# A change to a kernel

A Trainium2 kernel in raw Bass. Each change is traced through the code before it is run; then its result is given, and at the end why.

## The inputs

From the reference program:

~~~python
D_MODEL = 1024
BATCH = 1
SEQ = 256
DEPTH = 2
N_A_LAYERS = DEPTH // 2
N_B_LAYERS = DEPTH - N_A_LAYERS
DN_ALPHA = (2 * DEPTH) ** 0.25
DN_BETA = (8 * DEPTH) ** -0.25
LN_EPS = 1e-5
SSM_EXPAND = 2
SSM_D_INNER = SSM_EXPAND * D_MODEL
SSM_HEAD_DIM = 64
SSM_HEADS = SSM_D_INNER // SSM_HEAD_DIM
SSM_GROUPS = 4
SSM_STATE = 128
SSM_CONV = 4
SSM_CHUNK = 128
SSM_CONV_DIM = SSM_D_INNER + 2 * SSM_GROUPS * SSM_STATE
SSM_IN_DIM = SSM_D_INNER + SSM_CONV_DIM + SSM_HEADS
ATTN_HEAD_DIM = 64
ATTN_GROUPS = ((128, 1, 6), (512, 4, 5), (2048, 16, 5))
ATTN_HEADS = sum(g[2] for g in ATTN_GROUPS)
ATTN_WIDTH = ATTN_HEADS * ATTN_HEAD_DIM
ATTN_BLOCK = 128
N_BUCKETS = 32
MAX_DISTANCE = 2048
MOE_GROUPS = 4
MOE_EXPERTS_PER_GROUP = 8
MOE_TOP_K = 2
MOE_D_FF = 512
kernel_name = 'yoco_ssd_dilated_attn_hmoe'
~~~

The reference program's inputs, by name, type and shape:

~~~text
x: float32 [1, 256, 1024]
ssm_in_w: float32 [1, 1024, 5152]
ssm_conv_w: float32 [1, 4, 3072]
ssm_conv_b: float32 [1, 3072]
ssm_dt_bias: float32 [1, 32]
ssm_a_log: float32 [1, 32]
ssm_d: float32 [1, 32]
ssm_norm_w: float32 [1, 2048]
ssm_out_w: float32 [1, 2048, 1024]
kv_w: float32 [1024, 2048]
attn_q_w: float32 [1, 1024, 1024]
attn_o_w: float32 [1, 1024, 1024]
rel_bias: float32 [32, 16]
moe_group_w: float32 [2, 1024, 4]
moe_group_b: float32 [2, 4]
moe_expert_w: float32 [2, 4, 1024, 8]
moe_expert_b: float32 [2, 4, 8]
moe_gate_w: float32 [2, 4, 8, 1024, 512]
moe_up_w: float32 [2, 4, 8, 1024, 512]
moe_down_w: float32 [2, 4, 8, 512, 1024]
ln_g: float32 [2, 2, 1024]
ln_b: float32 [2, 2, 1024]
~~~

## The kernel

This version passes the check below. Parts that the changes do not touch are left out, as marked.

~~~python
import numpy as np
import concourse.bass as bass
from concourse import mybir
from contextlib import ExitStack
F32 = mybir.dt.float32
F32R = mybir.dt.float32r
ALU = mybir.AluOpType
ACT = mybir.ActivationFunctionType
AX = mybir.AxisListType
P = 128
D = 1024
S = 256
TB = S // P
KD = D // P
# ... lines 15 to 21 left out
E = 32
# ... lines 23 to 25 left out
NITEM = 44
assert CAND == P and NITEM >= E + (2 * S - E) // CAP + 5
RING = 6
SLOT = 4096
# ... lines 30 to 40 left out
C_ID, C_TRI, C_STRI, C_ONE, C_IOTA = 136, 264, 392, 520, 648
# ... lines 42 to 45 left out
C_LNB = C_LNG + 4 * KD
C_EXP = C_LNB + 4 * KD
C_THR = C_EXP + 1
C_K = C_THR + 1
C_END = C_K + 1
R_DTB, R_AL, R_DS, R_RB = 0, 32, 64, 96
R_END = R_RB + 2 * RC
def program(nc, x, xT, consts, rows, in_w, out_w, kv_w, q_w, o_w, bias_pack, gate_w, up_w, down_w,
            ln_g, ln_b, out):
    ctx = ExitStack()
    with ctx:
        def sem(name):
            return ctx.enter_context(nc.semaphore(name))
        arena_words = 28400
        with nc.sbuf_tensor("split_ring", [P, RING, SLOT], F32R) as split_ring:
            pass
        ring = ctx.enter_context(nc.sbuf_tensor("ring", [P, RING, SLOT], F32))
        with nc.sbuf_tensor("split_arena", [P, arena_words], F32R) as split_arena:
# ... lines 64 to 66 left out
        bank = [ctx.enter_context(nc.psum_tensor(f"bank{i}", [P, 512], F32)) for i in range(8)]
# ... lines 68 to 73 left out
        cst = take(C_END)
# ... lines 75 to 84 left out
        ones = cst[:, C_ONE:C_ONE + P]
# ... lines 86 to 121 left out
        hidT = take(512).rearrange("p (k c) -> p k c", k=4)
        selc = take(TB * P).rearrange("p (t c) -> p t c", t=TB)
        slot_gate = take(2)
# ... lines 125 to 134 left out
        tablesT = take(2 * TB * P)
        is_item = take(NITEM)
# ... lines 137 to 139 left out
        selT = split_arena[:, selT_at:selT_at + S]
        y_high = split_arena[:, yhigh_at:yhigh_at + D]
        y_low = split_arena[:, ylow_at:ylow_at + D]
# ... lines 143 to 148 left out
        v = take(TB * D).rearrange("p (t d) -> p t d", t=TB)
        osb = take(TB * D).rearrange("p (t d) -> p t d", t=TB)
# ... lines 151 to 162 left out
        small = ctx.enter_context(nc.sbuf_tensor("small", [P, 2, NITEM + 1], mybir.dt.int32))
        idx = ctx.enter_context(nc.sbuf_tensor("idx", [P, 32], mybir.dt.uint32))
        first = ctx.enter_context(nc.sbuf_tensor("first", [P, 2, 2], mybir.dt.int32))
        dec_flat = dec.rearrange("p c r i -> p (c r i)")
# ... lines 167 to 172 stand in the diff
        ln_in = sem("ln_in")
        dve_c, act_c, pool_c = sem("dve_c"), sem("act_c"), sem("pool_c")
        dt_mm, dt_a, dt_b, dt_c, dt_dve, acs_mm, dt_ready = (sem(n) for n in (
            "dt_mm", "dt_a", "dt_b", "dt_c", "dt_dve", "acs_mm", "dt_ready"))
        x_split = sem("x_split")
        w_high, w_low_p, w_low_v = sem("w_high"), sem("w_low_p"), sem("w_low_v")
        ch_mm, ch_seed, ch_conv, ch_silu = sem("ch_mm"), sem("ch_seed"), sem("ch_conv"), sem("ch_silu")
        cb_mm, cb_ready, btok_mm, btok_ready = sem("cb_mm"), sem("cb_ready"), sem("btok_mm"), sem("btok_ready")
        xt_mm, xt_ready = sem("xt_mm"), sem("xt_ready")
        dec_mm, dec_sub, dec_exp, dec_ready = sem("dec_mm"), sem("dec_sub"), sem("dec_exp"), sem("dec_ready")
        z_mm, z_ready, xw_ready, xd_ready = sem("z_mm"), sem("z_ready"), sem("xw_ready"), sem("xd_ready")
        st_mm, st_ready, yd_mm, yo_mm, y_gated, y_sq, y_ready = (sem(n) for n in (
            "st_mm", "st_ready", "yd_mm", "yo_mm", "y_gated", "y_sq", "y_ready"))
        yT_mm, yT_ready, yT_rest = sem("yT_mm"), sem("yT_ready"), sem("yT_rest")
        tb_mm, tb_row, tb_out, tb_in = sem("tb_mm"), sem("tb_row"), sem("tb_out"), sem("tb_in")
        var_ready, rstd_ready = sem("var_ready"), sem("rstd_ready")
        mix_mm = sem("mix_mm")
        h_ready = sem("h_ready")
        h_final = [sem(f"h_final{t}") for t in range(TB)]
        xn_ready = sem("xn_ready")
        hT_mm = sem("hT_mm")
        hT_a, hT_v = sem("hT_a"), sem("hT_v")
        aT_rest = sem("aT_rest")
        out_done = sem("out_done")
        att = {n: sem("att_" + n) for n in (
            "proj", "ev_a", "ev_v", "score", "negmax", "prob", "pt", "ptc", "pv", "oc",
# ... lines 199 to 208 stand in the diff
            n = [0]
            def link(ins):
                n[0] += 1
                ins.then_inc(s, 1)
                eng.wait_ge(s, n[0])
            return link
        def slab(w, i, k):
# ... lines 216 to 221 stand in the diff
        pre += [(J_Z + 2 * i, wide, slab(in_w, 6 + i, KD)) for i in range(4)]
        pre += [(J_OUT + 2 * i, tall, slab(out_w, i, 4)) for i in range(4)]
        mid = [(J_ATT + 2 * i, wide, slab(w, c, KD)) for i, (w, c) in enumerate((
            (kv_w, 0), (q_w, 0), (kv_w, 2), (kv_w, 3), (kv_w, 1), (q_w, 1)))]
        mid += [(J_ATT + 12 + 2 * i, tall, slab(o_w, i, 4)) for i in (0, 1)]
        def unit_buffer(u):
            kind, n = UNITS[u][:2]
            if kind == "V":
                return v[:, n % 2, (n // 2) * 512:(n // 2 + 1) * 512]
            return (kT if kind == "K" else qT)[:, n, :]
        def further_pairs(eng, L):
            return eng.value_load(small[0:1, L, NITEM:NITEM + 1], min_val=3, max_val=NITEM // 2 - 3)
        def first_two(eng, L):
            return [eng.value_load(first[0:1, L, i:i + 1], min_val=0, max_val=E - 1) for i in range(2)]
        def split_low(eng, unit, i, done):
            eng.wait_ge(w_high, i)
            unit.tensor_tensor(w_split[:, i % NSPLIT, 1], wide(J_IN + i // 4)[:, :, (i % 4) * P:(i % 4 + 1) * P],
                               w_split[:, i % NSPLIT, 0], ALU.subtract).then_inc(done, 1)
        @block.sync
        def _(sp):
            sp.dma_start(hT[:, :, :], xT).then_inc(x_in, 16)
            sp.dma_start(wide(0)[:, :, 0:P], slab(in_w, 0, KD)[:, :, 0:P]).then_inc(x_in, 16)
# ... lines 244 to 268 stand in the diff
                    load(j, shape, src)
                else:
                    sp.dma_start(wide(0)[:, :, P:512], slab(in_w, 0, KD)[:, :, P:512]).then_inc(w_full[0], 16)
                    sp.dma_start(cst[:, :], consts).then_inc(c_in, 16)
            pairs0 = load_moe(0, J_MOE0, 0)
            for j, shape, src in mid:
                load(j, shape, src, pairs0)
            load_moe(1, J_MOE1, pairs0)
            for t in range(TB):
                sp.wait_ge(h_final[t], 1)
                sp.dma_start(out[0, t * P:(t + 1) * P, :], h[:, t, :]).then_inc(out_done, 16)
            sp.wait_ge(out_done, 16 * TB)
        def filled(eng, j, pairs=None):
# ... lines 282 to 294 stand in the diff
            n = 16 * ((j + 1) // RING) + 4 * (c + 1)
            eng.wait_ge(w_full[(j + 1) % RING], n if pairs is None else pairs * 16 + n)
            here = slice(c * CH, (c + 1) * CH)
            unit.tensor_tensor(split_ring[:, j % RING, here], ring[:, j % RING, here],
                               split_ring[:, (j + 1) % RING, here], ALU.subtract).then_inc(done, 1)
        def high_low(j, k_tiles):
            return [split_ring[:, jj % RING, :].rearrange("p (k n) -> p k n", k=k_tiles) for jj in (j + 1, j)]
# ... lines 302 to 305 left out
        def token_transposes(pe, src, first_bank, done):
            for k in range(KD):
                for t in range(TB):
                    b = bank[first_bank + k // 2]
                    c = (k % 2) * S + t * P
                    last = nc.tensor.transpose(b[:, c:c + P], src[:, t, k * P:(k + 1) * P], ident)
# ... lines 312 to 314 left out
        def _(pe):
            mm = nc.tensor.matmul
            pe.wait_ge(x_in, 32)
            def channel_tile(i):
# ... lines 319 to 323 left out
                if i == 0:
                    for k in range(KD):
                        last = mm(bank[0][:, 0:S], wide(j)[:, k, 0:P], hT[:, k, :], start=k == 0, stop=k == KD - 1)
                else:
# ... lines 328 to 334 left out
                    for n, (w, a) in enumerate(((high, xT_high), (high, xT_low), (low, xT_high))):
                        for k in range(KD):
                            last = mm(bank[i % 2][:, 0:S], w[:, k, :], a[:, k, :], start=n == 0 and k == 0,
# ... lines 338 to 344 stand in the diff
                    pe.wait_ge(xt_ready, i - 1)
                for t in range(TB):
                    last = nc.tensor.transpose(bank[4 + i % 2][:, t * P:(t + 1) * P],
                                               xcm[:, i % 2, t * P:(t + 1) * P], ident)
                last.then_inc(xt_mm, 1)
            for i in range(8):
                channel_tile(i)
                if i == 1:
                    pe.wait_ge(c_in, 16)
                    for t in range(TB):
                        for k in range(KD):
                            last = mm(bank[6][:, t * NH:(t + 1) * NH], hT[:, k, t * P:(t + 1) * P],
                                      cst[:, C_DTW + k * NH:C_DTW + (k + 1) * NH], start=k == 0, stop=k == KD - 1)
                    last.then_inc(dt_mm, 1)
                    for L in range(2):
                        for k in range(KD):
                            c, b = C_RW + (L * KD + k) * RC, C_LNB + 2 * L * KD + k
                            mm(bank[7][:, 400 + L * RC:400 + (L + 1) * RC], cst[:, b:b + 1].to_broadcast([P, P]),
                               cst[:, c:c + RC], start=k == 0, stop=k == KD - 1)
                    pe.wait_ge(b_in, 16)
                    mm(bank[7][0:AH, 0:384], bp[:, 768:768 + AH], bp[:, 0:384], start=True,
# ... lines 366 to 368 left out
            for t in range(TB):
                mm(bank[7][:, t * NH:(t + 1) * NH], tri, dts[:, 2, t, :], start=True, stop=True)
            mm(bank[7][:, 64:64 + NH], ones, dts[:, 2, 0, :], start=True, stop=True).then_inc(acs_mm, 1)
# ... lines 372 to 397 left out
            def z_tile(g, t):
# ... lines 399 to 403 left out
                for k in range(KD):
                    if k % 2 == 0:
                        pe.wait_ge(piece_low, 4 * g + k // 2 + 1)
                    for n, (a, w) in enumerate(((xT_high, w_high_), (xT_low, w_high_), (xT_high, w_low_))):
                        mm(bank[2 + t][:, :], a[:, k, t * P:(t + 1) * P], w[:, k, :], start=k == 0 and n == 0,
# ... lines 409 to 414 left out
            for g in range(G):
# ... lines 416 to 419 left out
                for c in range(TB):
                    for r in range(HG):
                        b = bank[4 + 2 * c + r // 4]
                        a = dts[:, 2, c, g * HG + r:g * HG + r + 1]
                        last = mm(b[:, (r % 4) * P:(r % 4 + 1) * P], a.to_broadcast([P, P]), tri,
                                  start=True, stop=True)
                last.then_inc(dec_mm, 1)
                z_tile(g, 1)
# ... lines 428 to 434 stand in the diff
                if g:
                    y_transposes(g - 1, 6)
                pe.wait_ge(dec_ready, g + 1)
                for c in range(TB):
                    for r in range(HG):
                        last = mm(bank[c][:, r * HD:(r + 1) * HD], dec[:, c, r, :],
# ... lines 441 to 444 left out
                mm(bank[3][:, :], bcT[:, G + g, P:2 * P], stT[:, :], start=True, stop=True).then_inc(yo_mm, 1)
            pe.wait_ge(yT_rest, 12)
            def out_block(i, tiles, halves=(0, 1)):
# ... lines 448 to 452 left out
                for t in tiles:
                    for n, (a, w) in enumerate(((yT_high, w_high_), (yT_high, w_low_), (yT_low, w_high_))):
                        for c in halves:
                            last = mm(bank[4 + 2 * t + c][:, :], a[:, i, t * P:(t + 1) * P],
                                      w[:, i % 4, c * 512:(c + 1) * 512], start=i == 0 and n == 0,
                                      stop=i == 15 and n == 2, skip_group_check=True)
                return last
            for i in range(8):
                out_block(i, range(TB))
                if i % 4 == 3:
                    pe.drain().then_inc(w_used, 2)
            y_transposes(3, 0)
            for i in range(8, 12):
                out_block(i, (0,))
            pe.wait_ge(yT_rest, 16)
            def last_blocks(t):
                for c in range(2):
# ... lines 470 to 474 left out
            def router_logits(L, t):
                first_bank = t_bank(2 * L) + 2 * t
                for half in range(2):
                    if t == 0:
                        pe.wait_ge(hT_a, 5 * L + half + 1)
                    else:
                        pe.wait_ge(hT_v if half else hT_a, 3 * L + 1 if half else 5 * L + 3)
                    for k in range(4 * half, 4 * half + 4):
                        c = C_RW + (L * KD + k) * RC
                        last = mm(bank[logit_bank(L)][:, t * RC:(t + 1) * RC], hT[:, k, t * P:(t + 1) * P], cst[:, c:c + RC],
                                  start=k == 0, stop=k == KD - 1)
                last.then_inc(moe[L]["logit"], 1)
# ... lines 487 to 490 left out
                    last = nc.tensor.transpose(b[:, (k % 4) * P:(k % 4 + 1) * P], h[:, t, k * P:(k + 1) * P], ident)
                    if k % 4 == 3:
                        last.then_inc(hT_mm, 1)
            last_blocks(0)
            for i in range(8, 12):
                last = out_block(i, (1,))
            last.then_inc(w_used, 2)
            turn_normed(0, 0)
            last_blocks(1)
            pe.drain().then_inc(w_used, 2)
            def keep_clock(n, b):
                for _ in range(n):
                    mm(bank[b][:, :], ident, cst[:, C_RW:C_RW + 512], start=True, stop=True)
            def normed():
                for t in range(TB):
                    pe.wait_ge(xn_ready, TB + t + 1)
# ... lines 507 to 511 left out
            def gather(m, half, wait):
                pe.wait_ge(m["sel"], wait)
                for k in range(4):
                    for t in range(TB):
                        d = (4 * half + k) * P
# ... lines 517 to 538 stand in the diff
                for t in range(TB):
                    nc.tensor.transpose(bank[7][:, t * P:(t + 1) * P], selc[:, t, :], ident)
                for t in range(TB):
                    last = mm(bank[7][:, S:S + 1], selg[:, t, :], ones[:, 0:1], start=t == 0, stop=t == TB - 1)
                last.then_inc(m["slot_turned"], 1)
                if following:
# ... lines 545 to 548 left out
                last.then_inc(m["hid_turned"], 1)
                if following:
                    gather(m, 1, q + 2)
                pe.wait_ge(m["hidT"], q + 1)
                def combine(c):
                    if c == 0:
                        pe.wait_ge(m["selT"], q + 1)
                    pe.wait_ge(m["y_high"], q * 2 + (c + 1))
                    pe.wait_ge(m["y_low"], q * 2 + (c + 1))
                    cc = slice(c * 512, (c + 1) * 512)
                    for t, _, b in COMBINE[2 * c:2 * c + 2]:
                        mm(bank[b][:, :], selT[:, t * P:(t + 1) * P], y_high[:, cc], start=True, stop=False)
                        mm(bank[b][:, :], selT[:, t * P:(t + 1) * P], y_low[:, cc], start=False,
                           stop=True).then_inc(m["comb"], 1)
                for c in range(2):
                    for k in range(4):
# ... lines 565 to 584 stand in the diff
                pe.wait_ge(m["mask"], L + 1)
                mask = rt[:, 0:TB * E].rearrange("p (t e) -> p t e", t=TB)
                b = bank[4]
                mm(b[:, 0:E], stri, mask[:, 0, :], start=True, stop=True)
                mm(b[:, E:2 * E], stri, mask[:, 1, :], start=True, stop=False)
                mm(b[:, E:2 * E], ones, mask[:, 0, :], start=False, stop=True)
                for i in range(NBLK):
                    for t in range(TB):
                        last = mm(b[i * E:(i + 1) * E, 2 * E:2 * E + 1], mask[:, t, :], ones[:, 0:1],
                                  start=t == 0, stop=t == TB - 1)
                last.then_inc(m["rank"], 1)
                pe.wait_ge(h_ready, L * 2 + 1)
                gather(m, 0, 1)
                pe.wait_ge(m["active"], L + 1)
                active = rt[:, 380:381]
                mm(bank[5][:, 0:1], stri, active, start=True, stop=True).then_inc(m["place"], 1)
                gather(m, 1, 1)
                pe.wait_ge(m["table"], L + 1)
                for a in range(2):
                    for t in range(TB):
# ... lines 605 to 623 stand in the diff
            turn_normed(0, 1)
            router_logits(0, 1)
            pairs0 = experts(0, J_MOE0, None)
            normed()
            def project(u):
                kind, n, j, first, last_use = UNITS[u]
# ... lines 630 to 632 left out
                for n3, (w, a) in enumerate(((w_high_, aT_high), (w_low_, aT_high), (w_high_, aT_low))):
                    if u == 0 and n3 == 2:
                        pe.wait_ge(aT_rest, 4)
                    for k in range(KD):
                        if first and n3 == 0 and k % 2 == 0:
# ... lines 638 to 641 left out
                        if kind == "V":
                            last = mm(bank[u % 2][:, :], a[:, k, (n % 2) * P:(n % 2 + 1) * P], w[:, k, :], **ends)
                        else:
# ... lines 645 to 651 stand in the diff
            def scores(n):
                projected(UNIT_OF_HEADS[n // 2])
                if n >= 2:
                    pe.wait_ge(att["prob"], n - 1)
                b, r, k = bank[4 + n % 2], HD * (n % 2), n // 2
                mm(b[:, 0:P], qT[r:r + HD, k, 0:P], kT[r:r + HD, k, 0:P], start=True, stop=True)
                mm(b[:, P:P + S], qT[r:r + HD, k, P:S], kT[r:r + HD, k, :], start=True,
# ... lines 659 to 667 left out
            def values(n):
# ... lines 669 to 673 left out
                mm(b[:, c:c + HD], pT[:, n % 2, 0:P], v[:, 0, n2:n2 + HD], start=True, stop=True)
                mm(b[:, c + HD:c + P], pT[:, n % 2, P:2 * P], v[:, 0, n2:n2 + HD], start=True, stop=False)
                mm(b[:, c + HD:c + P], pT[:, n % 2, 2 * P:3 * P], v[:, 1, n2:n2 + HD], start=False,
                   stop=True).then_inc(att["pv"], 1)
            for kind, n in ATT_ORDER:
                if kind == "project":
                    project(n)
                elif kind == "scores":
                    scores(n)
                elif kind == "turn":
# ... lines 684 to 689 left out
            def o_block(k, tiles, halves=(0, 1)):
# ... lines 691 to 696 left out
                for t in tiles:
                    for n, (a, w) in enumerate(((oT_high, w_high_), (oT_high, w_low_), (oT_low, w_high_))):
                        for c in halves:
                            last = mm(bank[2 * t + c][:, :], a[:, k, t * P:(t + 1) * P],
                                      w[:, k % 4, c * 512:(c + 1) * 512], start=k == 0 and n == 0,
                                      stop=k == KD - 1 and n == 2, skip_group_check=True)
# ... lines 703 to 715 stand in the diff
            router_logits(1, 1)
            experts(1, J_MOE1, pairs0)
        @block.gpsimd
        def _(pool):
# ... lines 720 to 730 left out
            for g in range(G):
                heads = slice(g * HG, (g + 1) * HG)
# ... lines 733 to 765 left out
            for n, st in enumerate((lnst, lnst, lnst2, lnst)):
                if n == 1:
                    pool.wait_ge(moe[0]["route"], 1)
# ... lines 769 to 790 left out
        def _(act):
# ... lines 792 to 815 left out
            def seed(i):
# ... lines 817 to 819 left out
                A(conv_acc[:, i % 2, :], bank[i % 2][:, 0:S], ACT.Identity, scale=cw(chan[i], 3),
                  bias=cst[:, C_CB + chan[i]:C_CB + chan[i] + 1]).then_inc(ch_seed, 1)
# ... lines 822 to 858 left out
            def yT_copy(g, first_bank):
                act.wait_ge(yT_mm, g + 1)
                for i in range(4 * g, 4 * g + 4):
                    A(yT_high[:, i, :], bank[first_bank + (i % 4) // 2][:, (i % 2) * S:(i % 2 + 1) * S], ACT.Copy,
                      scale=cst[:, C_NW + i:C_NW + i + 1]).then_inc(yT_ready, 1)
# ... lines 864 to 894 left out
            def copy_turned(L, t, half):
                act.wait_ge(hT_mm, 8 * L + 2 * t + half + 1)
                A(hT[:, 4 * half:4 * half + 4, t * P:(t + 1) * P],
                  bank[t_bank(2 * L) + 2 * t + half][:, :].rearrange("p (k s) -> p k s", k=4), ACT.Copy).then_inc(hT_a, 1)
            def copy_hT():
                for i in (0, 2):
                    act.wait_ge(hT_mm, 4 + i + 1)
                    for k in (2 * i, 2 * i + 1):
                        g, b = C_LNG + KD + k, C_LNB + KD + k
                        A(hT[:, k, :], bank[4 + i][:, (k % 2) * S:(k % 2 + 1) * S], ACT.Identity,
                          scale=cst[:, g:g + 1], bias=cst[:, b:b + 1])
                        last = A(aT_high[:, k, :], bank[4 + i][:, (k % 2) * S:(k % 2 + 1) * S], ACT.Identity,
                                 scale=cst[:, g:g + 1], bias=cst[:, b:b + 1])
                    last.then_inc(hT_a, 1)
            def copy_exT(m, n):
                act.wait_ge(m["gathered"], n * 2 - 1)
# ... lines 911 to 917 stand in the diff
                act.wait_ge(m["slot_gate"], q + 1)
                act.wait_ge(m["added"], q * 4 + 1)
                A(selT, bank[7][:, 0:S], ACT.Copy).then_inc(m["selT"], 1)
                if following:
                    copy_exT(m, q + 2)
                for c in range(2):
# ... lines 924 to 933 stand in the diff
                    for chunk in (2, 3):
                        high_chunk(act, J_ATT, chunk, q + 1)
            def experts(L, base, before):
                m = moe[L]
                act.wait_ge(m["gsub"], L + 1)
                ge = rt[:, 64:72]
                A(ge, ge, ACT.Exp).then_inc(m["gexp"], 1)
                act.wait_ge(m["dsub"], L + 1)
                A(rt[:, 72:74], rt[:, 72:74], ACT.Exp).then_inc(m["dexp"], 1)
                copy_exT(m, 1)
                act.wait_ge(m["turned"], L + 1)
                A(tablesT, bank[6][:, :], ACT.Copy).then_inc(m["turnedc"], 1)
                act.wait_ge(h_ready, L * 2 + 1)
                A(yacc[:, :, :], h[:, :, :], ACT.Copy, scale=ALPHA).then_inc(m["added"], 1)
                act.wait_ge(m["route"], L + 1)
                further = further_pairs(act, L)
                with act.Fori(0, further) as q:
                    expert_pair(m, base, q, before, True)
                expert_pair(m, base, further, before, False)
                return further + 1
# ... lines 954 to 957 left out
            pairs0 = experts(0, J_MOE0, None)
# ... lines 959 to 1013 left out
        def _(dve):
# ... lines 1015 to 1039 left out
            def likely_experts(L):
# ... lines 1041 to 1059 left out
                V.tensor_copy(first[:, L, :], at[:, 0:2]).then_inc(moe[L]["first"], 1)
# ... lines 1061 to 1176 left out
            def copy_hT():
                for i in (1, 3):
                    dve.wait_ge(hT_mm, 4 + i + 1)
                    for k in (2 * i, 2 * i + 1):
                        g, b = C_LNG + KD + k, C_LNB + KD + k
                        last = V.tensor_scalar(hT[:, k, :], bank[4 + i][:, (k % 2) * S:(k % 2 + 1) * S],
                                               cst[:, g:g + 1], cst[:, b:b + 1], ALU.mult, ALU.add)
                    link(last)
                    V.tensor_copy(aT_high[:, 2 * i:2 * i + 2, :], hT[:, 2 * i:2 * i + 2, :]).then_inc(hT_v, 1)
                for i in range(4):
# ... lines 1187 to 1190 left out
                    two = slice(2 * i, 2 * i + 2)
# ... lines 1192 to 1195 left out
            def of_pair(table, q):
                return table[:, :, bass.ds(q * 2, 2)].unsqueeze(3).to_broadcast([P, TB, 2, CAP])
# ... lines 1198 to 1206 left out
            def copy_exT(m, n):
                dve.wait_ge(m["gathered"], n * 2)
                V.tensor_copy(exT[:, 4:8, :], bank[1][:, :].rearrange("p (k c) -> p k c", k=4)
# ... lines 1210 to 1216 stand in the diff
                dve.wait_ge(m["hid_turned"], q + 1)
                V.tensor_copy(hidT.rearrange("p k c -> p (k c)"), bank[4][:, :]).then_inc(m["hidT"], 1)
                if following:
                    copy_exT(m, q + 2)
                    select_slots(m, q + 1)
                    select(m, of_pair(rank_item, q + 2))
                def rest(c):
                    cc = slice(c * 512, (c + 1) * 512)
                    dve.wait_ge(m["y_high"], q * 2 + (c + 1))
                    V.scalar_tensor_tensor(y_low[:, cc], bank[5 + c][:, :], slot_gate[:, 0:1], y_high[:, cc],
                                           ALU.mult, ALU.subtract).then_inc(m["y_low"], 1)
                def add(i):
                    t, c, b = COMBINE[i]
                    dve.wait_ge(m["comb"], q * 4 + (i + 1))
                    a = yacc[:, t, c * 512:(c + 1) * 512]
                    V.tensor_tensor(a, a, bank[b][:, :], ALU.add).then_inc(m["added"], 1)
                if following:
                    rest(0)
                    rest(1)
                    for i in range(4):
                        add(i)
                    return
                rest(0)
                add(0)
                add(1)
                dve.wait_ge(m["added"], q * 4 + 3)
                column_sums(lnst, yacc, 0, 0)
                rest(1)
                column_sums(lnst, yacc, 1, 0)
                for t in range(TB):
                    add(2 + t)
                    dve.wait_ge(m["added"], q * 4 + (4 + t))
                    column_sums(lnst, yacc, t, 1)
                    variance(lnst, t)
            def experts(L, base, before):
# ... lines 1252 to 1271 left out
                dve.wait_ge(m["first"], L + 1)
                guess = first_two(dve, L)
# ... lines 1274 to 1302 left out
                for i, e in enumerate(guess):
                    ins = T(sel[:, :, i * CAP:(i + 1) * CAP], iota.unsqueeze(1).to_broadcast([P, TB, CAP]),
                            gt[:, :, bass.ds(e, 1)].to_broadcast([P, TB, CAP]), ALU.is_equal)
                ins.then_inc(m["sel"], 1)
                active = rt[:, 380:381]
                T(active, bank[4][:, 2 * E:2 * E + 1], threshold[:, L:L + 1], ALU.is_gt).then_inc(m["active"], 1)
                for b in range(NBLK):
                    V.tensor_scalar(tables[:, 0, :, b * E:(b + 1) * E], gt, -1.0 * CAP * b, None, ALU.add)
# ... lines 1311 to 1320 left out
                for b in range(NBLK):
                    ins = T(tables[:, 1, :, b * E:(b + 1) * E].rearrange("p t (g e) -> p t g e", g=G),
# ... lines 1323 to 1328 left out
                T(is_item, iota[:, 0:NITEM], cnt[:, 1:2].to_broadcast([P, NITEM]), ALU.is_equal).then_inc(m["item"], 1)
                copy_exT(m, 1)
                dve.wait_ge(m["listed"], L + 1)
                link(V.tensor_copy(small[0:1, L, 0:NITEM], bank[5][0:1, 64:64 + NITEM]))
                taken = bank[5][0:1, 130:128 + NITEM].rearrange("p (i two) -> p i two", two=2)
                link(V.tensor_reduce(cnt[0:1, 5:6], taken[:, :, 0], AX.X, ALU.add))
# ... lines 1335 to 1340 stand in the diff
                further = further_pairs(dve, L)
                select_slots(m, 0)
                select(m, of_pair(rank_item, 1))
                with dve.Fori(0, further) as q:
                    expert_pair(m, base, q, before, True)
                expert_pair(m, base, further, before, False)
                return further + 1
# ... lines 1348 to 1350 left out
            pairs0 = experts(0, J_MOE0, None)
# ... lines 1352 to 1418 left out
UNITS = [("K", i, J_ATT, i == 0, i == 3) for i in range(4)]
# ... lines 1420 to 1454 left out
def kernel(**inputs):
# ... lines 1456 to 1459 left out
    ca = np.ascontiguousarray
    lay = lambda w: w.reshape(KD, P, -1).transpose(1, 0, 2).reshape(P, -1)
    def by_columns(w):
        return ca(w.reshape(KD, P, -1, 512).transpose(2, 1, 0, 3)).reshape(-1, P, SLOT)
    def by_rows(w):
        return ca(w.reshape(-1, 4, P, D).transpose(0, 2, 1, 3)).reshape(-1, P, SLOT)
# ... lines 1466 to 1472 stand in the diff
    consts = np.concatenate([
        a["ssm_conv_w"][0].reshape(4, 24, P).transpose(2, 1, 0).reshape(P, 96),
        a["ssm_conv_b"][0].reshape(24, P).T,
        a["ssm_norm_w"][0].reshape(16, P).T,
        np.eye(P, dtype=f), (k[:, None] <= k[None]).astype(f), (k[:, None] < k[None]).astype(f),
        np.ones((P, P), f), np.broadcast_to(np.arange(1, CAP + 1, dtype=f), (P, CAP)),
        lay(router[0]), lay(router[1]), lay(a["ssm_in_w"][0][:, 5120:5152]),
        a["ln_g"].reshape(4 * KD, P).T, a["ln_b"].reshape(4 * KD, P).T,
        (k % E).astype(f)[:, None], (k // E * CAP + 0.5).astype(f)[:, None], k.astype(f)[:, None]], 1)
    rows = np.concatenate([a["ssm_dt_bias"][0], a["ssm_a_log"][0], a["ssm_d"][0]]
                          + [b for i in range(2) for b in (a["moe_group_b"][i], np.full(4, -3.0e38, f),
                                                             a["moe_expert_b"][i].reshape(-1))])
# ... lines 1485 to 1489 left out
    arrays = {
        "x": ca(a["x"]), "xT": ca(a["x"][0].T.reshape(KD, P, S).transpose(1, 0, 2)),
        "consts": ca(consts), "rows": ca(rows), "in_w": in_blocks, "out_w": by_rows(a["ssm_out_w"][0]),
        "kv_w": by_columns(a["kv_w"]), "q_w": by_columns(a["attn_q_w"][0]), "o_w": by_rows(a["attn_o_w"][0]),
        "bias_pack": bias_pack,
        "gate_w": expert_in(a["moe_gate_w"]), "up_w": expert_in(a["moe_up_w"]),
        "down_w": expert_out(a["moe_down_w"]), "ln_g": ca(a["ln_g"]), "ln_b": ca(a["ln_b"]),
    }
    nc = bacc.Bacc("TRN2", target_bir_lowering=False, num_devices=1)
    args = [nc.dram_tensor("in_" + n, v.shape, F32, kind="ExternalInput").ap() for n, v in arrays.items()]
    args.append(nc.dram_tensor("out_0", (1, S, D), F32, kind="ExternalOutput").ap())
# ... lines 1501 to 1503 left out
~~~

## The check

Each version is built for the chip and then run in the instruction-level simulator with its race detector on. The run must end, and the outputs must be finite and agree with the reference within bounds. A version can fail by a data race, a semaphore race, a deadlock, NaN or inf, wrong values, a read of memory that it has not written, or a refusal by the build. The simulator fills memory that was never written with NaN and refuses most reads of bytes that still belong to an earlier tile.

## Change 1, to the kernel above

~~~diff
--- before.py
+++ after.py
@@ -167,6 +167,7 @@
         bp = dec_flat[0:32, 0:384 * 2 + AH]
         trow = dec_flat[0:AH, 1024:1024 + 384]
         w_full = [sem(f"w_full{i}") for i in range(RING)]
+        w_second = [sem(f"w_second{i}") for i in range(RING)]
         piece_low = sem("piece_low")
         w_used = sem("w_used")
         x_in, c_in, r_in, h_in, b_in = (sem(n) for n in ("x_in", "c_in", "r_in", "h_in", "b_in"))
@@ -199,10 +200,10 @@
             "ln", "lse", "wexp", "o", "oT", "oTa", "oTl")}
         routing = {n: sem("route_" + n) for n in (
             "first", "logit", "gsub", "gexp", "dsub", "dexp", "mask", "rank", "active", "place", "table", "turned",
-            "turnedc", "item", "listed", "route")}
+            "turnedc", "item", "listed", "ranked", "route")}
         moe = [routing | {n: sem(f"moe{L}_" + n) for n in (
             "sel", "gathered", "exT_a", "exT_v", "silu", "hid", "slot_sel", "slot_turned",
-            "slot_gate", "selT", "hid_turned", "hidT", "down_first", "y_high", "y_low", "comb", "added",
+            "slot_gate", "selT", "hid_turned", "hidT", "y_high", "y_low", "comb", "added",
             "end")} for L in range(2)]
         block = ctx.enter_context(nc.Block())
         def in_order(eng, s):
@@ -216,6 +217,8 @@
             return w[i].rearrange("p (k n) -> p k n", k=k)
         def wide(j):
             return ring[:, j % RING, :].rearrange("p (k n) -> p k n", k=KD)
+        def by_columns_down(j):
+            return ring[:, j % RING, :].rearrange("p (c k n) -> p c k n", c=2, k=4)
         def tall(j):
             return ring[:, j % RING, :].rearrange("p (k n) -> p k n", k=4)
         pre = [(J_IN + i, wide, slab(in_w, i, KD)) for i in range(6)]
@@ -244,25 +247,39 @@
             def load(j, shape, src, pairs=None):
                 if j >= RING:
                     n = j - RING + 1
-                    sp.wait_ge(w_used, n if pairs is None else pairs * 6 + n)
+                    sp.wait_ge(w_used, 2 * n if pairs is None else pairs * 12 + (2 * n + 1))
                 sp.dma_start(shape(j), src).then_inc(w_full[j % RING], 16)
-            def load_pair(L, base, q, experts):
-                for i, (w, shape) in enumerate(((gate_w, wide), (gate_w, wide), (up_w, wide), (up_w, wide),
-                                                (down_w, tall), (down_w, tall))):
-                    j = base + i
-                    sp.wait_ge(w_used, q * 6 + (j - RING + 1))
-                    k = 4 if shape is tall else KD
-                    src = w[L, bass.ds(experts[i % 2], 1)].rearrange("e p (k n) -> p (e k) n", k=k)
-                    sp.dma_start(shape(j), src).then_inc(w_full[j % RING], 16)
+            def load_kind(L, base, q, experts, kind, halves=False, first=False):
+                w = (gate_w, up_w, down_w)[kind]
+                for half in range(2 if halves else 1):
+                    here = slice(half * SLOT // 2, (half + 1) * SLOT // 2) if halves else slice(0, SLOT)
+                    for e in range(2):
+                        j = base + 2 * kind + e
+                        last_half = half if halves else 1
+                        free = 2 * (2 * kind + e + 1) if first else 4 * kind + 2 * last_half + e + 1
+                        sp.wait_ge(w_used, q * 12 + (2 * (base - RING) + free))
+                        src = w[L, bass.ds(experts[e], 1), :, here].rearrange("e p x -> p (e x)")
+                        sp.dma_start(ring[:, j % RING, here], src).then_inc((w_second if half else w_full)[j % RING], 16)
             def load_moe(L, base, before):
                 sp.wait_ge(moe[L]["first"], L + 1)
-                load_pair(L, base, before, first_two(sp, L))
+                guess = first_two(sp, L)
+                for kind in range(3):
+                    load_kind(L, base, before, guess, kind, first=True)
                 sp.wait_ge(moe[L]["route"], L + 1)
                 further = further_pairs(sp, L)
-                with sp.Fori(0, further) as p:
-                    e = [sp.value_load(small[0:1, L, bass.ds(p * 2 + 2 + i, 1)], min_val=0, max_val=E - 1)
-                         for i in range(2)]
-                    load_pair(L, base, p + (before + 1), e)
+                def experts(p):
+                    return [sp.value_load(small[0:1, L, bass.ds(p * 2 + 2 + i, 1)], min_val=0, max_val=E - 1)
+                            for i in range(2)]
+                second = experts(0)
+                for kind in range(3):
+                    load_kind(L, base, before + 1, second, kind, halves=kind < 2)
+                with sp.Fori(1, further - 1) as p:
+                    e = experts(p)
+                    for kind in range(3):
+                        load_kind(L, base, p + (before + 1), e, kind)
+                last = experts(further - 1)
+                for kind in range(3):
+                    load_kind(L, base, further + before, last, kind, halves=kind == 2)
                 return further + (before + 1)
             for j, shape, src in pre:
                 if j:
@@ -282,13 +299,13 @@
             n = 16 * (j // RING + 1)
             eng.wait_ge(w_full[j % RING], n if pairs is None else pairs * 16 + n)
         def consumed(eng, base, q, before, n):
-            eng.wait_ge(w_used, (q if before is None else before + q) * 6 + (base + n))
+            eng.wait_ge(w_used, (q if before is None else before + q) * 12 + (2 * base + n))
         CH = SLOT // 4
         def high_chunk(act, j, c, pairs=None):
             if c == 0:
                 filled(act, j, pairs)
                 n = j + 1 - RING + 1
-                act.wait_ge(w_used, n if pairs is None else pairs * 6 + n)
+                act.wait_ge(w_used, 2 * n if pairs is None else pairs * 12 + 2 * n)
             nc.scalar.activation(split_ring[:, (j + 1) % RING, c * CH:(c + 1) * CH],
                                  ring[:, j % RING, c * CH:(c + 1) * CH], ACT.Copy).then_inc(w_full[(j + 1) % RING], 4)
         def low_chunk(eng, unit, done, j, c, pairs=None):
@@ -338,7 +355,7 @@
                                       stop=n == 2 and k == KD - 1)
                 last.then_inc(ch_mm, 1)
                 if i % 4 == 3:
-                    pe.drain().then_inc(w_used, 1)
+                    pe.drain().then_inc(w_used, 2)
             def xs_transpose(i):
                 pe.wait_ge(ch_silu, 8 + i + 1)
                 if i >= 2:
@@ -428,7 +445,7 @@
                 if g:
                     z_tile(g, 0)
                 pe.drain().then_inc(z_mm, 1)
-                pe.drain().then_inc(w_used, 2)
+                pe.drain().then_inc(w_used, 4)
                 pe.wait_ge(xw_ready, g + 1)
                 pe.wait_ge(dec_sub, g + 1)
                 mm(bank[4][:, :], btok[:, g, :], xw[:, :], start=True, stop=True).then_inc(st_mm, 1)
@@ -517,22 +534,30 @@
                         last = mm(bank[half][:, k * P:(k + 1) * P], h[:, t, d:d + P], sel[:, t, :],
                                   start=t == 0, stop=t == TB - 1)
                 last.then_inc(m["gathered"], 1)
-            def expert_in(base, q, before, first, out_bank):
+            def expert_in(base, q, before, first, out_bank, halves, between=None):
                 for k in range(KD):
+                    if between:
+                        between(k)
                     for e in range(2):
                         if k == 0:
                             filled(pe, base + first + e, q if before is None else before + q)
+                        if k == KD // 2 and halves:
+                            pe.wait_ge(w_second[(base + first + e) % RING], 16 if before is None else 32)
                         last = mm(bank[out_bank][64 * e:64 * e + 64, :], exT[:, k, 64 * e:64 * e + 64],
                                   wide(base + first + e)[:, k, :], start=k == 0, stop=k == KD - 1)
-                        if k == KD - 1:
+                        if k % 4 == 3:
                             last.then_inc(w_used, 1)
-            def gate(L, base, q, before):
+            def gate(L, base, q, before, halves=False, between=None):
+                def second_rows(k):
+                    if between:
+                        between(k)
+                    if k == KD // 2:
+                        pe.wait_ge(moe[L]["exT_v"], q + 1)
                 pe.wait_ge(moe[L]["exT_a"], q + 1)
-                pe.wait_ge(moe[L]["exT_v"], q + 1)
-                expert_in(base, q, before, 0, 2)
-            def up(L, base, q, before):
-                expert_in(base, q, before, 2, 3)
-            def expert_pair(L, base, q, before, following):
+                expert_in(base, q, before, 0, 2, halves, second_rows)
+            def up(L, base, q, before, halves=False):
+                expert_in(base, q, before, 2, 3, halves)
+            def expert_pair(L, base, q, before, following, halves=False):
                 m = moe[L]
                 pe.wait_ge(m["slot_sel"], q + 1)
                 pe.wait_ge(m["added"], q * 4 + 1)
@@ -565,20 +590,20 @@
                         for e in range(2):
                             if k == 0 and c == 0:
                                 filled(pe, base + 4 + e, q if before is None else before + q)
+                            elif k == 0 and not following:
+                                pe.wait_ge(w_second[(base + 4 + e) % RING], 16 if before is None else 32)
                             last = mm(bank[5 + c][64 * e:64 * e + 64, :], hidT[:, k, 64 * e:64 * e + 64],
-                                      tall(base + 4 + e)[:, k, c * 512:(c + 1) * 512], start=k == 0, stop=k == 3)
-                            if k == 3 and c == 1:
+                                      by_columns_down(base + 4 + e)[:, c, k, :], start=k == 0, stop=k == 3)
+                            if k == 3:
                                 last.then_inc(w_used, 1)
                         if c and k == 1 and not following:
                             combine(0)
-                    if c == 0:
-                        last.then_inc(m["down_first"], 1)
                 if following:
-                    gate(L, base, q + 1, before)
+                    gate(L, base, q + 1, before, halves)
                     combine(0)
                 combine(1)
                 if following:
-                    up(L, base, q + 1, before)
+                    up(L, base, q + 1, before, halves)
             def experts(L, base, before):
                 m = moe[L]
                 keep_clock(3, 6)
@@ -605,19 +630,24 @@
                         c = (a * TB + t) * P
                         last = nc.tensor.transpose(bank[6][:, c:c + P], tables[:, a, t, :], ident)
                 last.then_inc(m["turned"], 1)
-                pe.wait_ge(m["item"], L + 1)
-                mm(bank[5][0:1, 64:64 + NITEM], cst[:, C_EXP:C_EXP + 1], is_item, start=True, stop=True)
-                mm(bank[5][0:1, 128:128 + NITEM], ones[:, 0:1], is_item, start=True, stop=True)
-                pe.wait_ge(m["turnedc"], L + 1)
-                for i in range(2 * TB):
-                    last = mm(bank[7][:, i * NITEM:(i + 1) * NITEM], tablesT[:, i * P:(i + 1) * P], is_item,
-                              start=True, stop=True)
-                last.then_inc(m["listed"], 1)
-                gate(L, base, 0, before)
+                def lists(k):
+                    if k == 2:
+                        pe.wait_ge(m["item"], L + 1)
+                        mm(bank[5][0:1, 64:64 + NITEM], cst[:, C_EXP:C_EXP + 1], is_item, start=True, stop=True)
+                        mm(bank[5][0:1, 128:128 + NITEM], ones[:, 0:1], is_item, start=True,
+                           stop=True).then_inc(m["listed"], 1)
+                    if k == 4:
+                        pe.wait_ge(m["turnedc"], L + 1)
+                        for i in range(2 * TB):
+                            last = mm(bank[7][:, i * NITEM:(i + 1) * NITEM], tablesT[:, i * P:(i + 1) * P], is_item,
+                                      start=True, stop=True)
+                        last.then_inc(m["ranked"], 1)
+                gate(L, base, 0, before, between=lists)
                 up(L, base, 0, before)
                 pe.wait_ge(m["route"], L + 1)
                 further = further_pairs(pe, L)
-                with pe.Fori(0, further) as q:
+                expert_pair(L, base, 0, before, True, True)
+                with pe.Fori(1, further) as q:
                     expert_pair(L, base, q, before, True)
                 expert_pair(L, base, further, before, False)
                 return further + 1
@@ -645,7 +675,7 @@
                             last = mm(bank[u % 2][:, 0:S], w[:, k, (n % 4) * P:(n % 4 + 1) * P], a[:, k, :], **ends)
                 last.then_inc(att["proj"], 1)
                 if last_use:
-                    pe.drain().then_inc(w_used, 2)
+                    pe.drain().then_inc(w_used, 4)
             def projected(u):
                 pe.wait_ge(att["ev_a"], u // 2 + 1)
                 pe.wait_ge(att["ev_v"], (u + 1) // 2)
@@ -703,13 +733,13 @@
                 return last
             for k in range(4):
                 o_block(k, range(TB))
-            pe.drain().then_inc(w_used, 2)
+            pe.drain().then_inc(w_used, 4)
             for t in range(TB):
                 for c in range(2):
                     for k in range(4, KD):
                         last = o_block(k, (t,), (c,))
                     last.then_inc(mix_mm, 1)
-            pe.drain().then_inc(w_used, 2)
+            pe.drain().then_inc(w_used, 4)
             turn_normed(1, 0)
             router_logits(1, 0)
             turn_normed(1, 1)
@@ -911,7 +941,7 @@
                 A(exT[:, 0:4, :], bank[0][:, :].rearrange("p (k c) -> p k c", k=4),
                   ACT.Copy).then_inc(m["exT_a"], 1)
             def expert_pair(m, base, q, before, following):
-                consumed(act, base, q, before, 2)
+                consumed(act, base, q, before, 4)
                 act.wait_ge(m["hid"], q + 1)
                 A(silu_g[:, :], bank[2][:, :], ACT.Silu).then_inc(m["silu"], 1)
                 split_next = not following and base == J_MOE0
@@ -924,10 +954,7 @@
                     if c == 1 and split_next:
                         for chunk in (0, 1):
                             high_chunk(act, J_ATT, chunk, q + 1)
-                    if c == 0:
-                        act.wait_ge(m["down_first"], q + 1)
-                    else:
-                        consumed(act, base, q, before, 6)
+                    consumed(act, base, q, before, 10 + 2 * c)
                     A(y_high[:, c * 512:(c + 1) * 512], bank[5 + c][:, :], ACT.Copy,
                       scale=slot_gate[:, 0:1]).then_inc(m["y_high"], 1)
                 if split_next:
@@ -1210,7 +1237,7 @@
                               ).then_inc(m["exT_v"], 1)
             def expert_pair(m, base, q, before, following):
                 dve.wait_ge(m["silu"], q + 1)
-                consumed(dve, base, q, before, 4)
+                consumed(dve, base, q, before, 8)
                 V.tensor_tensor(hid[:, :], silu_g[:, :], bank[3][:, :], ALU.mult).then_inc(m["hid"], 1)
                 dve.wait_ge(m["slot_turned"], q + 1)
                 V.tensor_copy(slot_gate[:, 0:1], bank[7][:, S:S + 1]).then_inc(m["slot_gate"], 1)
@@ -1335,6 +1362,7 @@
                 link(V.tensor_copy(small[0:1, L, NITEM:NITEM + 1], cnt[0:1, 5:6]))
                 V.tensor_copy(cnt[:, 6:7], cnt[:, 0:1]).then_inc(m["route"], 1)
                 n = TB * NITEM
+                dve.wait_ge(m["ranked"], L + 1)
                 link(V.tensor_copy(rank_item.rearrange("p t i -> p (t i)"), bank[7][:, 0:n]))
                 link(V.tensor_copy(gate_item.rearrange("p t i -> p (t i)"), bank[7][:, n:2 * n]))
                 dve.wait_ge(m["route"], L + 1)
@@ -1466,7 +1494,7 @@
     in_cols = [4096, 4608, 2048, 2560, 3072, 3584, 0, 512, 1024, 1536]
     in_blocks = by_columns(np.concatenate([a["ssm_in_w"][0][:, c:c + 512] for c in in_cols], 1))
     expert_in = lambda w: ca(w.reshape(2 * E, KD, P, 512).transpose(0, 2, 1, 3)).reshape(2, E, P, SLOT)
-    expert_out = lambda w: ca(w.reshape(2 * E, 4, P, D).transpose(0, 2, 1, 3)).reshape(2, E, P, SLOT)
+    expert_out = lambda w: ca(w.reshape(2 * E, 4, P, 2, 512).transpose(0, 2, 3, 1, 4)).reshape(2, E, P, SLOT)
     k = np.arange(P)
     router = [np.concatenate([a["moe_group_w"][i], np.zeros((D, 4), f),
                               a["moe_expert_w"][i].transpose(1, 0, 2).reshape(D, E)], 1) for i in range(2)]
~~~

### Trace

1. The hunks in order.
- Adds `w_second[0..5]`.
- Adds `ranked` and drops `down_first`.
- Adds `by_columns_down`.
- Rewrites the SP loads (`load`, `load_kind`, `load_moe`), with `w_used` waits on a scale of two counts per ring slot, 12 per expert pair.
- `consumed` and `high_chunk` move to the same scale.
- Channel-tile drain: `w_used` 1 to 2. z drain: 2 to 4.
- `expert_in`, `gate`, `up`: an increment at k=3 and k=7, `w_second` waits, and a `between` callback.
- Down product: new layout, an increment at k=3 of each c.
- `lists` moves into `gate`; the first trip of the `Fori` is peeled.
- `project` drain 2 to 4; both `o_block` drains 2 to 4.
- ACT `consumed` 2 to 4, and 10/12 for the down halves; DVE `consumed` 4 to 8.
- DVE wait on `ranked`; host `expert_out` layout.

2. Down layout. Host: `reshape(2 * E, 4, P, 2, 512).transpose(0, 2, 3, 1, 4)` gives (expert, p, c, k, n), flattened to 4096 words. `by_columns_down` splits as "p (c k n)" with c=2, k=4, n=512, the same order. Columns 0 to 2047 are c=0, which is exactly `half` 0. This closes.

3. Which pairs are halved. SP loads pair 0 whole, pair 1 with `halves=kind < 2`, pairs 2 to further-1 whole, and pair `further` with `halves=kind == 2`. PE calls `expert_pair(L, base, 0, before, True, True)`, so `gate` and `up` of pair 1 wait on `w_second` at k=4. The down product of the last pair waits through `elif k == 0 and not following`. With `min_val=3`, pair 1 is never the last. Each slot gets 16 on `w_second` per layer, so 16 and then 32 fit, and `w_full` still gains 16 per load. This closes.

4. Scale inside one expert pair. The gate increments in the order e0 k3, e1 k3, e0 k7, e1 k7: 1 to 4. Up: 5 to 8. Down: c=0 gives 9 and 10, c=1 gives 11 and 12. The waits `consumed(..., 4)`, `8`, `10 + 2 * c` match. The freeing formula `4 * kind + 2 * last_half + e + 1` gives 1,2 / 3,4 for the gate halves, and 3,4 for a whole load. For the down halves of the last pair: 9,10 / 11,12. The scale within a pair closes.

5. Scale before the first pair: does every earlier consumer of a ring slot now add two? `load` waits `2 * n` with n = j-RING+1, so each slot consumed must count 2. The `pre` list has J_IN with 6 slots, J_Z with 4 slabs of two slots (8), and J_OUT with 4 slabs of two slots (8). The high copy takes the second slot, as `high_low` and `high_chunk` show. J_MOE0 itself is assigned in left-out lines. The old increments give its value: channel tiles 24/4 × 1 = 6, z 4 × 2 = 8, out 8, so 22. The old `consumed` of `base + 2` needed exactly that base.

6. New increments ahead of the experts.
- Channel tiles: `pe.drain().then_inc(w_used, 2)` six times, 12.
- z: `then_inc(w_used, 4)` four times, 16, running 28.
- Output projection: no hunk touches it, since the hunk at 428 and the hunk at 517 carry the same offset of 17. It keeps `if i % 4 == 3: pe.drain().then_inc(w_used, 2)` at i=3 and i=7, `last.then_inc(w_used, 2)` after blocks 8 to 11, and `pe.drain().then_inc(w_used, 2)` after `last_blocks(1)`.
- These add 8, where eight slots on the new scale need 16. The total is 36 instead of 44.

7. Could left-out lines supply the missing 8? They are unchanged, and the version before was balanced with 8 printed counts for 8 slots, so an extra hidden increment would have put the old scale off. The deficit stands.

8. Does the output projection itself still finish? Load j=14 waits 18, j=16 waits 22, j=18 waits 26, all met by 28. Load j=20 waits 2*15=30, met at i=3 (30). `high_chunk` for j=20 waits 2*16=32, met at i=7 (32). Blocks 8 to 11 give 34, and the end gives 36. So this part goes through with no hang, and no slot is overwritten early: the reached counts lag the true use.

9. First expert pair of layer 0, base 22, SP side. The wait is `q * 12 + (2 * (base - RING) + free)` with q=0, that is 32 + free.
- Gate e=0 needs 34 and e=1 needs 36; both are met at 36, so j=22 and 23 load.
- Up e=0 needs 38 and e=1 needs 40. The gate product needs only j=22 and 23, and adds 4, reaching 40, so both up loads go.
- The up product adds 4, reaching 44. Down loads need 42 and 44, and go.
SP does not stop here; the gate's own counts stand in for the missing ones. The slots written were really free, so no race arises.

10. ACT side, q=0, `before=None`. `consumed(act, base, q, before, 4)` waits 0*12 + 2*22 + 4 = 48. At that point PE has reached at most 44, after `up(L, base, 0, before)`. Is anything able to raise it to 48 first? The next increments are those of pair 0's down product. In `expert_pair` PE passes `pe.wait_ge(m["hidT"], q + 1)` before them.

11. Follow that wait. `hidT` is incremented by DVE after `dve.wait_ge(m["hid_turned"], q + 1)`. Earlier in the same DVE function, `hid` comes after `dve.wait_ge(m["silu"], q + 1)`. `silu` is incremented by ACT only after its wait for 48. PE waits on DVE, DVE on ACT, ACT on PE. SP cannot help: it only waits on `w_used`, and its next load, pair 1, needs 12 + 32 + 1 = 45 while the count stays at 44. The cycle is closed on every schedule.

12. Remaining places. `lists(2)` waits `item` and `lists(4)` waits `turnedc`. DVE increments `item` before `copy_exT(m, 1)`, and ACT copies `exT` before its `turnedc`, neither of which needs the gate to end, so no cycle there. Bank 2 is the gate's bank, banks 5 and 7 hold the lists, so the accumulation groups do not share a bank; the Trainium skill says a zero region is only the bank that the output lies in. DVE reads bank 7 after `ranked`. `second_rows` waits `exT_v` before k=4, the first read of `exT[:, 4:8]`. `project` and `o_block` are doubled: 6*4 + 8 = 32 for 16 slots.

13. Forecast. The new views, layout, halves and list order hold. The output projection was left on the old scale, so `w_used` is 8 short from the first expert pair on. The shortfall makes waits later, never earlier, so no race or wrong value precedes it. ACT waits for 48 with the count stuck at 44, and the kernel hangs in layer 0's first expert pair.

Verdict before the run: it deadlocks (chance of passing: 4 in 100).

### Result

The version deadlocked.

~~~text
DeadlockException: Deadlock detected!
simulate(): machine quiescent with 41 timeline(s) still parked — deadlock:
  core 0 I-2260: parked on SemWait { wait: SyncWait { sync_type: semaphore, id: 217, ant_name: Some("moe0_hid"), wait_mode: sem_ge_imm, wait_value: Some(2), wait_reg: None }, receive_overhead_ns: 29 }
  core 0 I-4110: parked on SemWait { wait: SyncWait { sync_type: semaphore, id: 105, ant_name: Some("w_full5"), wait_mode: sem_ge_reg, wait_value: None, wait_reg: Some("Pool_tmp_4107") }, receive_overhead_ns: 35 }
  core 0 I-4616: parked on SemWait { wait: SyncWait { sync_type: semaphore, id: 113, ant_name: Some("w_used"), wait_mode: sem_ge_reg, wait_value: None, wait_reg: Some("Activation_tmp_4612") }, receive_overhead_ns: 4 }
[cut]
~~~

## Trying a fix

Steps 6 and 10 found it: I-4616 is ACT's `w_used` wait in `consumed`. I-2260 awaits `moe0_hid` 2, likely PE's wait for the product behind that Silu. The three printed output-projection increments must add 4 each, restoring 44 at the source.

~~~diff
--- before.py
+++ after.py
@@ -478,5 +478,5 @@
                 out_block(i, range(TB))
                 if i % 4 == 3:
-                    pe.drain().then_inc(w_used, 2)
+                    pe.drain().then_inc(w_used, 4)
             y_transposes(3, 0)
             for i in range(8, 12):
@@ -512,8 +512,8 @@
             for i in range(8, 12):
                 last = out_block(i, (1,))
-            last.then_inc(w_used, 2)
+            last.then_inc(w_used, 4)
             turn_normed(0, 0)
             last_blocks(1)
-            pe.drain().then_inc(w_used, 2)
+            pe.drain().then_inc(w_used, 4)
             def keep_clock(n, b):
                 for _ in range(n):
~~~

After z the count is 28; the four output-projection increments now give 32, 36, 40 and 44, exactly twice the old running counts, so no slot is released early. The gate and up products bring 48 and 52, and ACT passes. Attention adds 32, which matches `J_MOE1` if it is 38. What remains at risk is a second fault in the split loads, the peeled pair or a left-out wait, none of which ran to the end before. Chance of passing: 88 in 100.

The patched version passed the check.

The patched version passed, which confirms that the missing eight counts were the fault. It was not run on a chip. The patch cures it and gives up no part of the change: no wait is added, and each increment still follows the product that uses its slots. The hunks at i = 3 and 7 and after blocks 8 to 11 were not tested apart. The owner of `moe0_hid`'s wait remains a guess at a left-out line.

## Why change 1 failed

The rule is that a wait for at least a count can end only if the increments that do not depend on the waiter reach that count. It is arithmetic in the code. Before the change one count stood for one ring slot everywhere, so the projection's eight counts matched its eight slots. The hang page of the Trainium skill lists unsatisfiable semaphore waits as a cause of hangs, so a chip would hang as well (not run).

The trace in hindsight. The forecast was right. Steps 6 and 10 decided it, and both hold. Step 5 inferred base 22, and step 6 the number of channel tiles, from partly left-out code. Step 11 closes the right cycle, though the message suggests that PE parks earlier, on `moe0_hid` in a left-out line, and not yet on `hidT`. Step 7's question of a hidden supplement is settled by the result and by the pass of the patched version.

To carry over. When a change rescales a shared counting semaphore, list every increment of it, including those in code that the diff does not touch, and add them up to each wait on the new scale, leaving out those that depend on that wait.
